# A change to a kernel

A Trainium2 kernel in raw Bass. Each change is traced through the code before it is run; then its result is given, and at the end why.

## The inputs

From the reference program:

~~~python
D_MODEL = 1024
BATCH = 1
SEQ = 256
DEPTH = 1
DEC_BATCH = 8
DEC_SEQ = 8
PAST_LEN = 2048
PAGE_SIZE = 128
CHUNK = 128
A_GROUPS = 8
A_GROUP_DIM = D_MODEL // 8
A_WIDTH = A_GROUPS * A_GROUP_DIM
POOL_WINDOWS = (2, 4, 8, 16)
POOL_GROUPS = len(POOL_WINDOWS)
POOL_GROUP_DIM = D_MODEL // 8
POOL_WIDTH = POOL_GROUPS * POOL_GROUP_DIM
POOL_HIST = max(POOL_WINDOWS) - 1
MEM_LEN = 256
MEM_HEADS = 4
MEM_HEAD_DIM = D_MODEL // 8
MEM_WIDTH = MEM_HEADS * MEM_HEAD_DIM
N_BRANCHES = 3
OFF_P = 2 * A_WIDTH
OFF_Q = OFF_P + POOL_WIDTH
OFF_G = OFF_Q + MEM_WIDTH
C_IN = OFF_G + N_BRANCHES * D_MODEL
N_EXPERTS = 32
TOP_K = 4
D_FF = D_MODEL
SWIGLU_LIMIT = 7.0
SWIGLU_ALPHA = 1.702
EXPERT_BLOCK = 128
LN_EPS = 1e-5
DN_ALPHA = (2 * DEPTH) ** 0.25
DN_BETA = (8 * DEPTH) ** -0.25
kernel_name = 'gated_hybrid_chunkmlp_pool_memattn_moe'
~~~

The reference program's inputs, by name, type and shape:

~~~text
x_prompt: float32 [1, 256, 1024]
x_sample: float32 [8, 8, 1024]
state_pool: float32 [1, 8, 15, 512]
cache_mem_k: float32 [1, 8, 256, 4, 128]
cache_mem_v: float32 [1, 8, 256, 4, 128]
mem_prompt: float32 [1, 256, 1024]
w_in: float32 [1, 1024, 6144]
b_in: float32 [1, 6144]
ln_v_g: float32 [1, 1024]
ln_v_b: float32 [1, 1024]
w_s: float32 [1, 8, 128, 128]
b_s: float32 [1, 8, 128]
w_a_out: float32 [1, 1024, 1024]
w_pool: float32 [1, 4, 128, 128]
ls_pool: float32 [1, 512]
w_b_out: float32 [1, 512, 1024]
w_mk: float32 [1, 1024, 512]
w_mv: float32 [1, 1024, 512]
w_m_out: float32 [1, 512, 1024]
w_o: float32 [1, 1024, 1024]
ln1_g: float32 [1, 1024]
ln1_b: float32 [1, 1024]
w_r: float32 [1, 1024, 32]
b_r: float32 [1, 32]
w1: float32 [1, 32, 1024, 2048]
b1: float32 [1, 32, 2048]
w2: float32 [1, 32, 1024, 1024]
b2: float32 [1, 32, 1024]
ln2_g: float32 [1, 1024]
ln2_b: float32 [1, 1024]
~~~

## The kernel

This version passes the check below. Parts that the changes do not touch are left out, as marked.

~~~python
from contextlib import ExitStack
import concourse.bass as bass
from concourse import mybir
F32 = mybir.dt.float32
F32R = mybir.dt.float32r
BF16 = mybir.dt.bfloat16
I32 = mybir.dt.int32
ALU = mybir.AluOpType
ACT = mybir.ActivationFunctionType
AX = mybir.AxisListType
P = 128
D = 1024
KD = D // P
HALF = D // 2
SEQ, NB, LS = 256, 8, 8
T = SEQ + NB * LS
ROWS = [128, 128, 64]
# ... lines 18 to 21 left out
NE, TOPK = 32, 4
CAP = 64
PASSES = T // CAP
SCALE = float(P) ** -0.5
# ... lines 26 to 69 left out
TILES = {key: n for n, key in enumerate(head_tiles())}
# ... lines 71 to 79 left out
def build(nc, a, o):
    ctx = ExitStack()
    with ctx:
        def sem(name):
            return ctx.enter_context(nc.semaphore(name))
# ... lines 85 to 90 left out
        def at(name, shape, off, dt=F32):
            return nc.alloc_sbuf_tensor_at(name, shape, dt, offset=off)
# ... lines 93 to 123 left out
        x_lo = at("x_lo", [P, 3, D], rC, F32R)
        rD = region(10240)
        xT_hi = at("xT_hi", [P, KD, T], rD, F32R)
# ... lines 127 to 133 stand in the diff
        mkT = at("mkT", [P, HEADS, MEM], rE + 8192)
        kTs = at("kTs", [P, NB, 2, MEM], rE)
        QSTEP = NB * LS + LS
# ... lines 137 to 139 left out
        b2x = at("b2x", [3 * NE, D], rE + 8192)
        x_hi = at("x_hi", [P, 3, D], rE, F32R)
# ... lines 142 to 165 left out
        xg = at("xg", [P, KD, 2, CAP], rJ)
# ... lines 167 to 179 left out
        ident = small("ident", [P, P])
# ... lines 181 to 187 left out
        selcol = small("selcol", [3 * NE, NE + 2])
        sel = small("sel", [3 * NE, 2, CAP], BF16)
# ... lines 190 to 198 left out
        gb1 = small("gb1", [P, 2, KD])
# ... lines 200 to 226 left out
        ps = ctx.enter_context(nc.psum_tensor("ps", [P, 8, 512], F32))
        slot_full = [sem(f"slot_full{i}") for i in range(HR)]
        big_full = [sem(f"big_full{i}") for i in range(BIGS)]
        spare_full = sem("spare_full")
        slot_free = sem("slot_free")
        bank_full = [sem(f"bank_full{i}") for i in range(8)]
        bank_free = [sem(f"bank_free{i}") for i in range(8)]
        x_in = [sem(f"x_in{tt}") for tt in range(3)]
        bias_in, vparam_in, const_in, ws_in, hist_in, ln_in, b1_in, b2_in = (sem(n) for n in (
            "bias_in", "vparam_in", "const_in", "ws_in", "hist_in", "ln_in", "b1_in", "b2_in"))
        cv_out, mkv_out, pout_out, hist_out, y_out = (sem(n) for n in (
            "cv_out", "mkv_out", "pout_out", "hist_out", "y_out"))
        consts, ops_pool, ops_dve = sem("consts"), sem("ops_pool"), sem("ops_dve")
        first_low = sem("first_low")
        w_high, w_low, x_high, mem_high, a_high, a_low, o_high, yb_high, h_high = (sem(n) for n in (
            "w_high", "w_low", "x_high", "mem_high", "a_high", "a_low", "o_high", "yb_high", "h_high"))
        gb1_in, ones_ready, wr_ready, quad_sum_ready = (sem(n) for n in ("gb1_in", "ones_ready", "wr_ready", "quad_sum_ready"))
        v_norm, wsT_ready, a_ready = (sem(n) for n in ("v_norm", "wsT_ready", "a_ready"))
        var_ready, std_ready, rstd_ready = sem("var_ready"), sem("std_ready"), sem("rstd_ready")
        sm_max, sm_done, qmask_ready, d_ready, h_added = (sem(n) for n in (
            "sm_max", "sm_done", "qmask_ready", "d_ready", "h_added"))
        norm2_ready = sem("norm2_ready")
        x1_left, x1_right, y_left, y_right, right_normal = (sem(n) for n in (
            "x1_left", "x1_right", "y_left", "y_right", "right_normal"))
        lg_ready, ge_ready, mask_ready, ebias_ready, npass_ready = (sem(n) for n in (
# ... lines 252 to 259 stand in the diff
            "sg_ready", "act_ready", "act_turned", "actT_ready"))
        last_done, last_added = sem("last_done"), sem("last_added")
        y_done, y_left_out, y_right_out, part_done, part_added = (sem(n) for n in (
            "y_done", "y_left_out", "y_right_out", "part_done", "part_added"))
        def bank(*key):
            return ps[:, TILES[key] % 8, :]
# ... lines 266 to 271 left out
        def copied(*key):
            return bank_free[TILES[key] % 8], TILES[key] // 8 + 1
# ... lines 274 to 295 left out
        BIAS = {k: v // P for k, v in OFF.items()}
        LS_COL = 48
# ... lines 298 to 308 left out
            return wcols(a[w], 256 * i)
        block = ctx.enter_context(nc.Block())
        def gate_used(n):
            return copied("wa", n) if n < KD else (h_added, n - KD + 1)
        GB, LB, XG, AT, YB, O0, ST = 0, 1, 2, 4, 5, 6, 7
        PAIRS = NE // 2
        LAST_PARTS = (4, 0, 1, 2, 3)
        LAST_BANKS = (AT, ST, YB, XG, O0)
        UP_PARTS = [(GB, 0), (GB, 1), (LB, 0), (LB, 1)]
        def norm_half(link, buf, tt, side, g, b):
            r, c = slice(0, ROWS[tt]), slice(HALF * side, HALF * side + HALF)
            v = buf[r, tt, c]
            link(nc.vector.scalar_tensor_tensor(out=v, in0=v, scalar=mv[r, tt, 0:1], in1=g[r, c],
# ... lines 322 to 327 stand in the diff
                 bank("x1T", tt, h)[:, 0:4 * m].rearrange("p (k t) -> p k t", k=4)).then_inc(*frees("x1T", tt, h))
        @block.sync
        def _(sp):
# ... lines 331 to 378 left out
            sp.wait_ge(ebias_ready, 1)
# ... lines 380 to 396 left out
            passes = sp.value_load(npass[0:1, 0:1], min_val=1, max_val=PASSES)
# ... lines 398 to 404 left out
            for h in range(2):
                sp.dma_start(o["y_s"][:, HALF * h:HALF * h + HALF], y2[64 * h:64 * h + 64, :]).then_inc(y_out, 16)
# ... lines 407 to 409 left out
            for h in range(2):
                sp.wait_ge(y_left, 3 + h)
                sp.dma_start(o["y_p"][P:2 * P, HALF * h:HALF * h + HALF],
                             yacc[:, 1, HALF * h:HALF * h + HALF]).then_inc(y_out, 16)
            sp.wait_ge(y_out, 80)
        @block.gpsimd
        def _(pool):
# ... lines 417 to 425 left out
            select(ident[:, :], ALU.not_equal, 1.0, 0, [[-1, P]], 1).then_inc(consts, 1)
# ... lines 427 to 442 left out
            pool.iota(slotj_i[:, :], [[1, CAP]], base=1, channel_multiplier=0).then_inc(consts, 1)
# ... lines 444 to 464 left out
            pool.tensor_tensor(channels(ring_lo[:, 0, :], 1), channels(ring[:, 0, :], 1),
                               channels(w_hi[:, 0, :], 1).bitcast(F32), ALU.subtract).then_inc(w_low, 1)
            lows(*SPLITS[at_v + 1:at_mk])
            pool.wait_ge(*copied("ws", 0))
            pool.wait_ge(*copied("ws", 1))
# ... lines 470 to 477 left out
            for m in range(2):
                pool.wait_ge(*copied("mv", m))
            pool.dma_start(o["mv"].rearrange("(m p) c -> p m c", m=2), mvp[:, :, :]).then_inc(mkv_out, 16)
            for m in range(2):
                pool.wait_ge(*copied("mkp", m))
            pool.dma_start(o["mk"].rearrange("(m p) c -> p m c", m=2), mkp[:, :, :]).then_inc(mkv_out, 16)
            lows(*SPLITS[at_gate:at_gate + 2])
            pool.wait_ge(*copied("pout", 0))
# ... lines 486 to 503 left out
            def right_half(nth, buf, tt, g, b):
                r, c = slice(0, ROWS[tt]), slice(HALF, D)
                pool.wait_ge(right_normal, nth)
                link(pool.tensor_tensor(buf[r, tt, c], buf[r, tt, c], g[r, c], ALU.mult))
                return pool.tensor_tensor(buf[r, tt, c], buf[r, tt, c], b[r, c], ALU.add)
            pool.wait_ge(*full(*last_use("wo", 3)))
            for tt in (2, 0):
                r = slice(0, ROWS[tt])
# ... lines 512 to 519 stand in the diff
            pool.wait_ge(pout_out, 32)
            pool.wait_ge(hist_out, 16)
        @block.scalar
        def _(act):
# ... lines 524 to 527 left out
            def high(*key):
# ... lines 529 to 532 left out
                act.copy(w_hi[:, i % 2, :], slot(*key)).then_inc(w_high, 1)
            def high_after(*key):
                high(*SPLITS[SPLITS.index(key) + 2])
            for k in range(KD):
                act.wait_ge(*full("xT", k))
                act.copy(xT_hi[:, k, :], bank("xT", k)[:, 0:T]).then_inc(x_high, 1)
# ... lines 539 to 544 left out
            def normal_right(nth, buf, tt, done):
                r = slice(0, ROWS[tt])
                act.wait_ge(rstd_ready, nth)
                act.activation(buf[r, tt, HALF:D], buf[r, tt, HALF:D], ACT.Identity, bias=shift[r, tt:tt + 1],
                               scale=rstd[r, tt:tt + 1]).then_inc(done, 1)
            act.wait_ge(*copied("bias", 0))
            for c in range(KD):
                act.wait_ge(*full("v", c))
                act.activation(vT[:, c, :], bank("v", c)[:, 0:T], ACT.Gelu_apprx_tanh,
                               bias=bT[:, BIAS["v"] + c:BIAS["v"] + c + 1]).then_inc(*frees("v", c))
                if c % 2:
                    high_after("v", c // 2)
            for c in range(KD):
                act.wait_ge(*full("u", c))
                act.activation(uT[:, c, :], bank("u", c)[:, 0:T], ACT.Gelu_apprx_tanh,
                               bias=bT[:, BIAS["u"] + c:BIAS["u"] + c + 1]).then_inc(*frees("u", c))
# ... lines 561 to 574 left out
            for g in range(GA):
                act.wait_ge(a_ready, g + 1)
                act.copy(aT_hi[:, g, :], uT[:, g, :]).then_inc(a_high, 1)
# ... lines 578 to 580 left out
            for i in range(2):
                act.wait_ge(*full("mkp", i))
                act.copy(mkp[:, i, :], bank("mkp", i)).then_inc(*frees("mkp", i))
            for h in range(HEADS):
                act.wait_ge(*full("q", h))
                act.activation(qT[:, h, :], bank("q", h)[:, 0:T], ACT.Identity,
                               bias=bT[:, BIAS["q"] + h:BIAS["q"] + h + 1]).then_inc(*frees("q", h))
                if h % 2:
                    high_after("q", h // 2)
            for g in range(PG):
                act.wait_ge(*full("p", g))
                act.activation(pcur[:, g, :], bank("p", g)[:, 0:T], ACT.Identity,
                               bias=bT[:, BIAS["p"] + g:BIAS["p"] + g + 1]).then_inc(*frees("p", g))
            for h in range(HEADS):
                act.wait_ge(sm_max, h + 1)
                for lt in range(2):
                    j = 2 * h + lt
                    ins = act.activation(Pp[:, h, lt, :], bank("sc", h)[:, lt * MEM:(lt + 1) * MEM], ACT.Exp,
                                         bias=nmx[:, j:j + 1], scale=SCALE, accum_out=ssum[:, j:j + 1])
                ins.then_inc(*frees("sc", h))
            for hp in range(2):
# ... lines 602 to 606 left out
                act.activation(Ps[:, hp, :], bank("ss", hp)[:, 0:MEM], ACT.Exp, bias=nmx[:, 8 + hp:9 + hp],
                               scale=SCALE, accum_out=ssum[:, 8 + hp:9 + hp]).then_inc(*frees("ss", hp))
            for kind, h in (("pt", 0), ("pt", 1), ("o", 0), ("pt", 2), ("o", 1), ("pt", 3), ("o", 2), ("o", 3)):
# ... lines 610 to 613 left out
                else:
                    act.copy(oT_hi[:, h, 0:SEQ], bank("o", h)[:, 0:SEQ]).then_inc(o_high, 1)
            act.wait_ge(*full("sv", 0))
            act.copy(sov[:, 0, :], bank("sv", 0)).then_inc(*frees("sv", 0))
            for i in range(2):
                high_after("p", i)
            def gate(kind, c, n):
# ... lines 621 to 623 left out
                act.activation(gbuf[:, n % 4, :], bank(kind, c)[:, 0:T], ACT.Sigmoid,
                               bias=bT[:, BIAS[kind] + c:BIAS[kind] + c + 1]).then_inc(*frees(kind, c))
# ... lines 626 to 630 left out
            for g in range(PG):
                act.wait_ge(*full("yb", g))
                act.activation(ybT_hi[:, g, :], bank("yb", g)[:, 0:T], ACT.Copy,
                               scale=bT[:, LS_COL + g:LS_COL + g + 1]).then_inc(yb_high, 1)
            for gk, wk, first in (("gB", "wb", KD), ("gM", "wm", 2 * KD)):
                for i in range(2):
# ... lines 637 to 642 left out
                    if wk == "wm":
                        for c in range(4 * i, 4 * i + 4):
                            act.wait_ge(h_added, KD + c + 1)
                            act.copy(hT_hi[:, c, :], bank("wm", c)[:, 0:T]).then_inc(h_high, 1)
                    if (wk, i) != ("wm", 0):
                        high_after(wk, i)
            for i in range(2):
                high_after("wo", i)
            def halve(tt):
# ... lines 652 to 658 stand in the diff
            root(5, 0)
            normal_right(5, x, 0, x1_right)
            halve(0)
            root(6, 1)
            normal_right(6, x, 1, x1_right)
            for tt, h in ((2, 0), (2, 1), (1, 1)):
# ... lines 665 to 699 stand in the diff
                    r = slice(64 * h, 64 * h + 64)
                    act.copy(to[r, :], ln2[r, i, HALF * h:HALF * h + HALF]).then_inc(norm2_ready, 1)
            pair(0, 0)
            with act.Fori(1, PAIRS) as i:
                pair(0, i)
            act.wait_ge(npass_ready, 1)
# ... lines 706 to 713 stand in the diff
                        pair(q, i)
            root(7, 2)
            root(8, 0)
            act.wait_ge(rstd_ready, 7)
            act.activation(yacc[:, 0, HALF:D], yacc[:, 0, HALF:D], ACT.Identity, bias=shift[:, 0:1],
                           scale=rstd[:, 0:1]).then_inc(right_normal, 1)
            root(9, 1)
        @block.vector
        def _(dve):
# ... lines 723 to 727 left out
            def moments(tt, parts, nth):
                r = slice(0, ROWS[tt])
                link(dve.bn_aggr(mv[r, tt, :], stats[r, tt, 0:parts, :].rearrange("p c s -> p (c s)")))
                dve.tensor_scalar(rstd[r, tt:tt + 1], mv[r, tt, 1:2], EPS, None, ALU.add).then_inc(var_ready, 1)
# ... lines 732 to 735 left out
            def inverse(tt, nth):
# ... lines 737 to 739 left out
                dve.tensor_scalar(shift[r, tt:tt + 1], mv[r, tt, 0:1], rstd[r, tt:tt + 1], -1.0,
                                  ALU.mult, ALU.mult).then_inc(rstd_ready, 1)
# ... lines 742 to 753 left out
            dve.tensor_tensor(channels(ring_lo[:, 0, :], 0), channels(ring[:, 0, :], 0),
                              channels(w_hi[:, 0, :], 0).bitcast(F32), ALU.subtract).then_inc(first_low, 1)
            dve.wait_ge(*full("bias", 0))
            dve.tensor_copy(bT[:, :], bank("bias", 0)[:, 0:52]).then_inc(*frees("bias", 0))
# ... lines 758 to 778 left out
            for nth, tt in enumerate(TILE_ORDER):
                r = slice(0, ROWS[tt])
                for h in range(2):
                    dve.wait_ge(*copied("vt", tt, h))
# ... lines 783 to 793 left out
            for i in range(4):
                dve.wait_ge(mem_high, i + 1)
                two = slice(2 * i, 2 * i + 2)
                dve.tensor_tensor(memT_lo[:, two, :], bank("mem", i).rearrange("p (k m) -> p k m", k=2),
                                  memT_hi[:, two, :].bitcast(F32), ALU.subtract).then_inc(*frees("mem", i))
            dve.wait_ge(*full("bd", 0))
            dve.tensor_tensor(bd[:, :, :], bank("bd", 0)[0:64, :].rearrange("p (g t) -> p g t", g=GA),
                              bdmask[:, :, :].rearrange("p b t -> p (b t)").unsqueeze(1)
                              .broadcast_to([NB * LS, GA, NB * LS]), ALU.mult).then_inc(*frees("bd", 0))
# ... lines 803 to 807 left out
            for g in range(GA):
# ... lines 809 to 819 left out
                dve.wait_ge(*copied("mix", g))
                dve.wait_ge(*copied("u", g))
                dve.tensor_tensor(uT[:, g, :], uT[:, g, :], tmp, ALU.mult).then_inc(a_ready, 1)
# ... lines 823 to 908 left out
            for g in range(PG):
                dve.wait_ge(*copied("p", g))
# ... lines 911 to 933 left out
            for c in range(KD):
                dve.wait_ge(*full("wa", c))
                dve.wait_ge(*copied("gA", c))
# ... lines 937 to 960 left out
            for g, w in (("gB", "wb"), ("gM", "wm")):
# ... lines 962 to 964 left out
                for c in range(KD):
                    dve.wait_ge(*full(w, c))
                    dve.wait_ge(*copied(g, c))
                    if g == "gB":
                        dve.tensor_tensor(gbuf[:, c % 4, :], bank(w, c)[:, 0:T], gbuf[:, c % 4, :], ALU.mult)\
                           .then_inc(*frees(w, c))
                        dve.wait_ge(*copied(w, c))
                        dve.tensor_tensor(hT[:, c, :], hT[:, c, :], gbuf[:, c % 4, :], ALU.add).then_inc(h_added, 1)
# ... lines 973 to 975 left out
                    dve.tensor_tensor(h, h, hT[:, c, :], ALU.add).then_inc(h_added, 1)
# ... lines 977 to 981 left out
            dve.tensor_tensor(brb[:, :], bank("rb", 0)[:, 0:NE], brb[:, :], ALU.add).then_inc(*frees("rb", 0))
            for s, tt in TOKEN_ORDER:
# ... lines 984 to 990 left out
                if (s, tt) == (0, 0):
                    dve.wait_ge(b1_in, 48)
                    three_parts(b1s, b1x).then_inc(ebias_ready, 1)
                dve.wait_ge(*copied("wo", s, tt))
# ... lines 995 to 1009 left out
            dve.wait_ge(*copied("rb", 0))
            for tt in TILE_ORDER:
                r = slice(0, ROWS[tt])
                dve.wait_ge(*full("rt", tt))
                dve.tensor_tensor(lg[r, tt, :], bank("rt", tt)[r, 0:NE], brb[r, :], ALU.add).then_inc(*frees("rt", tt))
                dve.wait_ge(*copied("rt", tt))
# ... lines 1016 to 1021 left out
            for tt in range(3):
                ins = dve.tensor_tensor_scan(ceq[:, tt, :], eq[:, tt, :], zeros32[:, :], nsel[:, tt:tt + 1],
                                             ALU.add, ALU.add)
            link(ins)
            link(dve.scalar_tensor_tensor(out=eq[:, :, :], in0=ceq[:, :, :], scalar=float(TOPK), in1=eq[:, :, :],
                                          op0=ALU.is_le, op1=ALU.mult))
# ... lines 1028 to 1035 stand in the diff
            rk = bank("rank", 0)[:, 0:4 * NE].rearrange("p (t e) -> p t e", t=4)
            dve.wait_ge(*full("rank", 0))
            dve.scalar_tensor_tensor(out=slotv[:, 0:2, 0:NE], in0=rk[:, 0:2, :], scalar=1.0, in1=mask[:, 0:2, :],
                                     op0=ALU.add, op1=ALU.mult)
            dve.scalar_tensor_tensor(out=slotv[0:64, 2, 0:NE], in0=rk[0:64, 2, :], scalar=1.0,
                                     in1=mask[0:64, 2, :], op0=ALU.add, op1=ALU.mult)
            dve.tensor_reduce(cmax[:, 0:1], rk[0:1, 3, :], AX.X, ALU.max).then_inc(*frees("rank", 0))
            dve.wait_ge(*copied("rank", 0))
            def picks(i):
                two = bass.ds(2 * i, 2)
                dve.tensor_tensor(pick[:, 0:2, :, :],
                                  slotj[:, :].unsqueeze(1).unsqueeze(1).broadcast_to([P, 2, 2, CAP]),
                                  slotv[:, 0:2, two].unsqueeze(3).broadcast_to([P, 2, 2, CAP]), ALU.is_equal)
# ... lines 1049 to 1057 stand in the diff
                dve.tensor_copy(ypair[row:row + CAP, HALF:D], ps[CAP:2 * CAP, YB, :]).then_inc(y_right_out, 1)
            def total(t):
                return y2 if t == 4 else yacc[:, t // 2, HALF * (t % 2):HALF * (t % 2) + HALF]
            def add_part(m, t):
                dve.wait_ge(part_done, 5 * m + t + 1)
# ... lines 1063 to 1069 stand in the diff
                        r = slice(0, ROWS[tt])
                        ins = dve.tensor_scalar(pickg[r, tt, par, :], slotj[r, :],
                                                slotv[r, tt, bass.ds(2 * i + par, 1)],
                                                gates[r, tt, bass.ds(2 * i + par, 1)], ALU.is_equal, ALU.mult)
                ins.then_inc(pickg_ready, 1)
                if first:
                    dve.wait_ge(x_split, 2)
                    dve.wait_ge(last_split, 2)
# ... lines 1078 to 1087 left out
                for par in range(2):
                    e = 2 * n + par
                    dve.wait_ge(up_done, e + 1)
                    dve.tensor_scalar(gm[:, :], ps[:, GB, :], SW_LIMIT, None, ALU.min).then_inc(gm_ready, 1)
# ... lines 1092 to 1095 left out
                    dve.scalar_tensor_tensor(out=act_s[:, :], in0=lin[:, :], scalar=1.0, in1=sg[:, :],
                                             op0=ALU.add, op1=ALU.mult).then_inc(act_ready, 1)
                    choose(2 * i + par + 2, par)
                    if par == 0:
                        if not first:
                            add_part(n - 1, 4)
                        right_output(e, 0)
                dve.wait_ge(pickT_turned, n + 1)
                dve.tensor_copy(pickT[:, :], ps[:, ST, 0:T]).then_inc(pickT_ready, 1)
# ... lines 1105 to 1118 stand in the diff
            link(dve.tensor_reduce(gsum[:, :], ge[:, :, :], AX.X, ALU.add))
            link(dve.reciprocal(gsum[:, :], gsum[:, :]))
            link(dve.tensor_tensor(gates[:, :, 0:NE], ge[:, :, :], gsum[:, :].unsqueeze(2).broadcast_to([P, 3, NE]),
                                   ALU.mult))
            pair(0, 0, first=True)
            with dve.Fori(1, PAIRS) as i:
                pair(0, i)
# ... lines 1126 to 1132 stand in the diff
                    dve.wait_ge(slots_moved, q)
                    picks(0)
                    with dve.Fori(0, PAIRS) as i:
                        pair(q, i)
            def last_add(t):
                nth = LAST_PARTS.index(t) + 1
                dve.wait_ge(last_done, nth)
                dve.tensor_tensor(total(t), ps[:, LAST_BANKS[t], :], total(t), ALU.add).then_inc(last_added, 1)
# ... lines 1141 to 1162 left out
            dve.scalar_tensor_tensor(out=y2, in0=y2, scalar=rstd[:, 2:3], in1=b2ln[:, :],
                                     op0=ALU.mult, op1=ALU.add).then_inc(y_left, 1)
# ... lines 1165 to 1170 left out
        def _(pe):
            def opens(*key):
                if TILES[key] >= 8:
                    pe.wait_ge(bank_free[TILES[key] % 8], TILES[key] // 8)
                return bank(*key)
            def contract(out, pairs):
                last = len(pairs) - 1
                for k, (lhsT, rhs) in enumerate(pairs):
                    ins = pe.matmul(out, lhsT, rhs, start=(k == 0), stop=(k == last))
                return ins
            def to_channels(kind, c, rhs, nk=KD):
# ... lines 1182 to 1186 left out
                for step, (w, x_part) in enumerate(((hi, 0), (hi, 1), (lo, 0))):
# ... lines 1188 to 1191 left out
                    for k in range(nk):
                        if (kind, c) == ("v", 0) and step < 2:
                            pe.wait_ge(*((x_high, k + 1), copied("xT", k))[step])
# ... lines 1195 to 1197 left out
            def to_tokens(kind, srcT, high):
# ... lines 1199 to 1202 left out
                for s, tt in TOKEN_ORDER:
# ... lines 1204 to 1206 left out
                    for j, sj in enumerate(ss):
# ... lines 1208 to 1211 left out
                        for n, (step, k) in enumerate(order):
                            if k == 0:
                                pe.wait_ge(w_high if step < 2 else w_low, SPLITS.index((kind, sj)) + 1)
                            if (s, tt) == (0, 0):
                                pe.wait_ge(*(copied("wm", k) if step == 1 else (high, k + 1)))
# ... lines 1217 to 1230 left out
            pe.transpose(opens("bias", 0)[:, 0:52], brow[:, :], ident[0:52, 0:52]).then_inc(*fills("bias", 0))
# ... lines 1232 to 1234 left out
            for tt in TILE_ORDER:
                for h in range(2):
                    out, m = opens("vt", tt, h), ROWS[tt]
                    for k in range(4):
                        pe.wait_ge(*copied("v", 4 * h + k))
# ... lines 1240 to 1332 left out
            for kind, h in (("pt", 0), ("pt", 1), ("o", 0), ("pt", 2), ("o", 1), ("pt", 3), ("o", 2), ("o", 3)):
# ... lines 1334 to 1341 left out
                else:
                    pe.wait_ge(*copied("pt", h))
                    for m in range(2):
                        pe.wait_ge(*copied("mv", m))
# ... lines 1346 to 1353 left out
            for hp in range(2):
                pe.wait_ge(*copied("pst", hp))
# ... lines 1356 to 1370 left out
            for i in range(2):
                pe.wait_ge(*copied("sv", i))
# ... lines 1373 to 1376 left out
            for g in range(PG):
                pe.wait_ge(*copied("p", g))
# ... lines 1379 to 1392 left out
            for gk, wk, rhs in (("gB", "wb", ybT), ("gM", "wm", oT)):
                for i in range(2):
                    for c in range(4 * i, 4 * i + 4):
                        to_channels(gk, c, xT)
                    for key in (("yb", c) for c in range(PG)) if wk == "wb" else (
                            ("o", 0), ("o", 1), ("o", 2), ("o", 3), ("so", 0), ("so", 1)):
                        pe.wait_ge(*copied(*key))
# ... lines 1400 to 1406 left out
            def keep_clock(out, n):
                for _ in range(n):
                    pe.matmul(out[:, 0:P], ident[:, :], ident[:, :], start=True, stop=True)
            for tt in TILE_ORDER:
                m, nth = ROWS[tt], TILE_ORDER.index(tt) + 1
                for h in range(2):
                    out = opens("x1T", tt, h)
                    pe.wait_ge((x1_left, x1_right)[h], nth)
                    for k in range(4):
                        c = HALF * h + 2 * P * (k // 2)
                        every_other = x[0:m, tt, c:c + 2 * P].rearrange("s (p k) -> s k p", k=2)[:, k % 2, :]
                        ins = pe.transpose(out[:, m * k:m * k + m], every_other, ident[0:m, 0:m])
                    ins.then_inc(*fills("x1T", tt, h))
            for part, tiles in enumerate(((2, 0), (1,))):
                cols = QUAD_COLS[part]
                out = opens("quad", part)
                for tt in tiles:
                    for h in range(2):
                        pe.wait_ge(*copied("x1T", tt, h))
# ... lines 1426 to 1429 left out
                ins.then_inc(*fills("quad", part))
            pe.wait_ge(quad_sum_ready, 1)
            for tt in TILE_ORDER:
                out = opens("rt", tt)
                pe.wait_ge(*copied("quad", 1 if tt == 1 else 0))
# ... lines 1435 to 1437 left out
            keep_clock(out, 6)
            pe.wait_ge(mask_ready, 1)
            for tt in range(4):
                m = ROWS[tt] if tt < 3 else P
                pairs = [(ones[0:ROWS[j], 0:m], mask[0:ROWS[j], j, :]) for j in range(tt)]
                if tt < 3:
# ... lines 1444 to 1465 stand in the diff
                    pe.matmul(ps[CAP * hh:CAP * hh + CAP, b, :], sel[:, par, :], b1s[:, 512 * p:512 * p + 512],
                              start=True, stop=False)
            def part(out, t):
                tt, dh = t // 2, t % 2
                if tt < 2:
                    return pe.matmul(out, pickT[:, P * tt:P * tt + P], ypair[:, HALF * dh:HALF * dh + HALF],
# ... lines 1472 to 1476 left out
            def combine_part(m, t):
# ... lines 1478 to 1483 left out
                part(ps[:, O0 + t % 2, :], t).then_inc(part_done, 1)
            def pair(q, i, first=False):
                n = q * PAIRS + i
# ... lines 1487 to 1499 stand in the diff
                            for dh in range(2):
                                pe.matmul(ps[CAP * dh:CAP * dh + CAP, YB, :], sel[:, par, :],
                                          b2s[:, 512 * dh:512 * dh + 512], start=True, stop=False)
                        if kk == 0:
                            pe.wait_ge(big_full[w1_big], 16 * (e + 1))
                        for p, (b, hh) in enumerate(UP_PARTS):
                            ins = pe.matmul(ps[CAP * hh:CAP * hh + CAP, b, :], xg[:, k, par, :],
                                            big[:, w1_big, SLOT * kk + 512 * p:SLOT * kk + 512 * p + 512],
                                            start=False, stop=(k == KD - 1))
                        if kk == 1:
# ... lines 1510 to 1522 stand in the diff
                        ins = pe.transpose(ps[:, AT, P * c:P * c + P], every_fourth, ident[:, :])
                    ins.then_inc(act_turned, 1)
                    if par == 1:
                        pe.wait_ge(pickg_ready, n + 1)
                        if not first:
# ... lines 1528 to 1535 left out
                    for j in range(2):
# ... lines 1537 to 1545 left out
                        w = w.rearrange("p (k n) -> p k n", k=4)
                        for kk in range(4):
                            for dh in range(2):
                                ins = pe.matmul(ps[CAP * dh:CAP * dh + CAP, YB, :], actT[:, kk, j, :],
# ... lines 1550 to 1565 stand in the diff
            pe.wait_ge(npass_ready, 1)
# ... lines 1567 to 1577 stand in the diff
            pe.wait_ge(y_left_out, passes * NE)
# ... lines 1579 to 1585 stand in the diff
        'ln1_b', 'w_r', 'b_r', 'w1', 'b1', 'w2', 'b2', 'ln2_g', 'ln2_b']
_OUTS = [('y_p', (SEQ, D), (1, SEQ, D)), ('y_s', (NB * LS, D), (NB, LS, D)),
         ('pool_p', (HIST, 512), (1, 1, HIST, 512)), ('pool_s', (NB, HIST, 512), (1, NB, HIST, 512)),
         ('mk', (MEM, 512), (1, 1, MEM, HEADS, P)), ('mv', (MEM, 512), (1, 1, MEM, HEADS, P)),
         ('cv', (NB * LS, D), (1, NB, LS, D))]
# ... lines 1591 to 1596 left out
    arrays, ins, outs = {}, {}, {}
# ... lines 1598 to 1601 left out
        ins[name] = nc.dram_tensor(f"in_{name}", v.shape, _mybir.dt.from_np(v.dtype), kind="ExternalInput").ap()
# ... lines 1603 to 1607 left out
~~~

## The check

Each version is built for the chip and then run in the instruction-level simulator with its race detector on. The run must end, and the outputs must be finite and agree with the reference within bounds. A version can fail by a data race, a semaphore race, a deadlock, NaN or inf, wrong values, a read of memory that it has not written, or a refusal by the build. The simulator fills memory that was never written with NaN and refuses most reads of bytes that still belong to an earlier tile. The race detector takes semaphore waits and drains, with what follows from them, as order. Queue order serves between TensorE's matmuls and transposes, except in the row-tile case below; on another engine it does not order a compute instruction's write after an earlier compute instruction's read, whatever the distance. It also counts as data races, when nothing orders them, two engines on one PSUM bank and 32-partition quadrant, reads included; two matmuls from different row tiles of one tiling mode into one bank and quadrant; and two Pool instructions in which different Q7 cores both read or both write the same 16 partitions, the cores being counted from each operand's start partition. A wait on an engine's compute instruction covers its earlier compute instructions. Most reads of SBUF or PSUM bytes last written under another tensor's name are refused, padding included.

## Change 1, to the kernel above

~~~diff
--- before.py
+++ after.py
@@ -127,7 +127,6 @@
         x1T = at("x1T", [P, KD, T], rD)
         pick = at("pick", [P, 3, 2, CAP], rD, F32R)
         pickg = at("pickg", [P, 3, 2, CAP], rD + 1536)
-        xrow = at("xrow", [P, D], rD + 3072)
         rE = region(23040)
         bvb = at("bvb", [P, 2, D], rE)
         memT_hi = at("memT_hi", [P, KD, MEM], rE + 12288, F32R)
@@ -252,8 +251,8 @@
             "lg_ready", "ge_ready", "mask_ready", "ebias_ready", "npass_ready"))
         slots_moved, pick_ready, sel_ready, pickg_ready, pickT_turned, pickT_ready = (sem(n) for n in (
             "slots_moved", "pick_ready", "sel_ready", "pickg_ready", "pickT_turned", "pickT_ready"))
-        x_halved, x_split, last_split, rows_done, rows_copied = (sem(n) for n in (
-            "x_halved", "x_split", "last_split", "rows_done", "rows_copied"))
+        x_halved, x_split, last_split, xg_first = (sem(n) for n in (
+            "x_halved", "x_split", "last_split", "xg_first"))
         xg_done, xg_ready, up_done, gm_ready, lin_ready = (sem(n) for n in (
             "xg_done", "xg_ready", "up_done", "gm_ready", "lin_ready"))
         sg_ready, act_ready, act_turned, actT_ready = (sem(n) for n in (
@@ -322,6 +321,10 @@
                                                 op0=ALU.subtract, op1=ALU.mult))
             return nc.vector.scalar_tensor_tensor(out=v, in0=v, scalar=rstd[r, tt:tt + 1], in1=b[r, c],
                                                   op0=ALU.mult, op1=ALU.add)
+        def by_pair(v):
+            return v.rearrange("s (j p k) -> s j k p", p=P, k=2)
+        def by_chunk(v):
+            return v.rearrange("s (j k p) -> s j k p", p=P, k=2)
         def turned(copy, tt, h):
             m = ROWS[tt]
             copy(x1T[:, 4 * h:4 * h + 4, ROUTER_COL[tt]:ROUTER_COL[tt] + m],
@@ -512,8 +515,8 @@
                 pool.wait_ge(x_halved, TILE_ORDER.index(tt) + 1)
                 if tt == 0:
                     pool.wait_ge(x1_left, 3)
-                pool.tensor_tensor(x_lo[r, tt, :], x[r, tt, :], x_hi[r, tt, :].bitcast(F32), ALU.subtract)\
-                    .then_inc(x_split, 1)
+                pool.tensor_tensor(by_chunk(x_lo[r, tt, :]), by_pair(x[r, tt, :]),
+                                   by_chunk(x_hi[r, tt, :]).bitcast(F32), ALU.subtract).then_inc(x_split, 1)
             right_half(1, yacc, 0, ln2[:, 0, :], ln2[:, 1, :]).then_inc(y_right, 1)
             pool.wait_ge(cv_out, 16)
             pool.wait_ge(mkv_out, 32)
@@ -652,7 +655,7 @@
                 r = slice(0, ROWS[tt])
                 act.wait_ge(x1_left, TILE_ORDER.index(tt) + 1)
                 act.wait_ge(x1_right, TILE_ORDER.index(tt) + 1)
-                act.copy(x_hi[r, tt, :], x[r, tt, :]).then_inc(x_halved, 1)
+                act.copy(by_chunk(x_hi[r, tt, :]), by_pair(x[r, tt, :])).then_inc(x_halved, 1)
             root(4, 2)
             normal_right(4, x, 2, x1_right)
             halve(2)
@@ -665,35 +668,34 @@
                 act.wait_ge(*full("x1T", tt, h))
                 turned(act.copy, tt, h)
             halve(1)
-            def rows_gathered(g, h):
-                act.wait_ge(rows_done, 2 * g + h + 1)
-                act.copy(xrow[:, HALF * h:HALF * h + HALF], ps[:, XG + h, :]).then_inc(rows_copied, 1)
+            def spread(k):
+                return act.activation(xg[:, k, :, :].rearrange("p e c -> p (e c)"),
+                                      ps[:, XG + k // 4, P * (k % 4):P * (k % 4) + P], ACT.Identity,
+                                      bias=gb1[:, 1, k:k + 1], scale=gb1[:, 0, k:k + 1])
             def gathered(g, h):
-                act.wait_ge(xg_done, 2 * g + h + 1)
+                act.wait_ge(xg_done, 2 * g + h + 2)
                 for k in range(4 * h, 4 * h + 4):
-                    ins = act.activation(xg[:, k, :, :].rearrange("p e c -> p (e c)"),
-                                         ps[:, XG + h, P * (k % 4):P * (k % 4) + P], ACT.Identity,
-                                         bias=gb1[:, 1, k:k + 1], scale=gb1[:, 0, k:k + 1])
+                    ins = spread(k)
                 ins.then_inc(xg_ready, 1)
             def pair(q, i):
                 for par in range(2):
                     e = (q * NE + 2 * i) + par
                     act.wait_ge(gm_ready, e + 1)
                     act.activation(sg[:, :], gm[:, :], ACT.Silu, scale=SW_ALPHA).then_inc(sg_ready, 1)
-                    rows_gathered(q * (PAIRS + 1) + i + 1, par)
                     act.wait_ge(act_turned, e + 1)
                     act.activation(actT[:, :, :, :], ps[:, AT, :].rearrange("p (c h s) -> p c h s", c=4, h=2),
                                    ACT.Copy, scale=1.0 / SW_ALPHA).then_inc(actT_ready, 1)
                     if par == 1:
-                        gathered(q * (PAIRS + 1) + i + 1, 0)
+                        for h in range(2):
+                            gathered(q * (PAIRS + 1) + i + 1, h)
                     act.wait_ge(y_done, e + 1)
                     act.copy(ypair[CAP * par:CAP * par + CAP, 0:512], ps[0:CAP, YB, :]).then_inc(y_left_out, 1)
-                gathered(q * (PAIRS + 1) + i + 1, 1)
-            for h in range(2):
-                rows_gathered(0, h)
-                gathered(0, h)
+            for j in range(2):
+                act.wait_ge(xg_done, j + 1)
+                spread(2 * j + 1).then_inc(xg_ready, 1)
             act.wait_ge(lg_ready, 1)
             act.activation(ge[:, :, :], ge[:, :, :], ACT.Exp).then_inc(ge_ready, 1)
+            gathered(0, 1)
             act.wait_ge(ln_in, 64)
             for i, to in enumerate((g2s, b2ln)):
                 for h in range(2):
@@ -706,8 +708,6 @@
             passes = act.value_load(npass[0:1, 0:1], min_val=1, max_val=PASSES)
             with act.If(passes > 1):
                 with act.Fori(1, passes) as q:
-                    for h in range(2):
-                        rows_gathered(q * (PAIRS + 1), h)
                     for h in range(2):
                         gathered(q * (PAIRS + 1), h)
                     with act.Fori(0, PAIRS) as i:
@@ -1028,8 +1028,13 @@
             dve.tensor_tensor(mask[:, :, :], gt[:, :, :], eq[:, :, :], ALU.add).then_inc(mask_ready, 1)
             def last_lower(h):
                 c = slice(HALF * h, HALF * h + HALF)
-                dve.tensor_tensor(x_lo[:, 1, c], x[:, 1, c], x_hi[:, 1, c].bitcast(F32), ALU.subtract)\
-                   .then_inc(last_split, 1)
+                dve.tensor_tensor(by_chunk(x_lo[:, 1, c]), by_pair(x[:, 1, c]), by_chunk(x_hi[:, 1, c]).bitcast(F32),
+                                  ALU.subtract).then_inc(last_split, 1)
+            def choose(e, par):
+                dve.tensor_copy(sel[:, par, :], selcol[:, bass.ds(e, 1)].broadcast_to([3 * NE, CAP]))\
+                   .then_inc(sel_ready, 1)
+            for par in range(2):
+                choose(par, par)
             dve.wait_ge(x_halved, 3)
             last_lower(0)
             dve.wait_ge(mask_ready, 1)
@@ -1049,9 +1054,6 @@
                 dve.tensor_tensor(pick[0:64, 2, :, :], slotj[0:64, :].unsqueeze(1).broadcast_to([64, 2, CAP]),
                                   slotv[0:64, 2, two].unsqueeze(2).broadcast_to([64, 2, CAP]), ALU.is_equal)\
                    .then_inc(pick_ready, 1)
-            def choose(e, par):
-                dve.tensor_copy(sel[:, par, :], selcol[:, bass.ds(e, 1)].broadcast_to([3 * NE, CAP]))\
-                   .then_inc(sel_ready, 1)
             def right_output(e, par):
                 row = CAP * par
                 dve.wait_ge(y_done, e + 1)
@@ -1063,7 +1065,7 @@
                 dve.tensor_tensor(total(t), ps[:, O0 + t % 2, :], total(t), ALU.add).then_inc(part_added, 1)
             def pair(q, i, first=False):
                 n = q * PAIRS + i
-                dve.wait_ge(rows_done, 2 * (q * (PAIRS + 1) + i + 1))
+                dve.wait_ge(xg_done, 2 * (q * (PAIRS + 1) + i + 1) + 1)
                 picks(i + 1)
                 for par in range(2):
                     for tt in range(3):
@@ -1105,14 +1107,17 @@
                 right_output(2 * n + 1, 1)
             dve.wait_ge(pout_out, 32)
             picks(0)
-            for par in range(2):
-                choose(par, par)
             last_lower(1)
             dve.tensor_tensor(ge[:, :, :], lg[:, :, :], top8[:, :, 0:1].broadcast_to([P, 3, NE]), ALU.subtract)\
                .then_inc(lg_ready, 1)
             link(dve.tensor_scalar(late[:, :], thr[:, :], cmax[:, 0:1], None, ALU.is_lt))
             link(dve.tensor_reduce(cmax[:, 1:2], late[:, :], AX.X, ALU.add))
             dve.tensor_scalar(npass[:, :], cmax[:, 1:2], 1.0, None, ALU.add).then_inc(npass_ready, 1)
+            for j in range(2):
+                dve.wait_ge(xg_done, j + 1)
+                dve.tensor_scalar(xg[:, 2 * j, :, :].rearrange("p e c -> p (e c)"),
+                                  ps[:, XG, 2 * P * j:2 * P * j + P], gb1[:, 0, 2 * j:2 * j + 1],
+                                  gb1[:, 1, 2 * j:2 * j + 1], ALU.mult, ALU.add).then_inc(xg_first, 1)
             dve.wait_ge(npass_ready, 1)
             dve.wait_ge(ge_ready, 1)
             link(dve.tensor_tensor(ge[:, :, :], ge[:, :, :], mask[:, :, :], ALU.mult))
@@ -1126,7 +1131,7 @@
             passes = dve.value_load(npass[0:1, 0:1], min_val=1, max_val=PASSES)
             with dve.If(passes > 1):
                 with dve.Fori(1, passes) as q:
-                    dve.wait_ge(rows_done, q * (2 * PAIRS + 2))
+                    dve.wait_ge(xg_done, q * (2 * PAIRS + 2) + 1)
                     dve.tensor_scalar(slotv[:, 0:2, 0:NE], slotv[:, 0:2, 0:NE], -float(CAP), None, ALU.add)
                     dve.tensor_scalar(slotv[0:64, 2, 0:NE], slotv[0:64, 2, 0:NE], -float(CAP), None, ALU.add)\
                        .then_inc(slots_moved, 1)
@@ -1444,22 +1449,16 @@
                     pairs.append((upper[0:m, 0:m], mask[0:m, tt, :]))
                 ins = contract(out[0:m, NE * tt:NE * tt + NE], pairs)
             ins.then_inc(*fills("rank", 0))
-            for key, n in TILES.items():
-                if n >= len(TILES) - 8:
-                    pe.wait_ge(*copied(*key))
-            def gather_rows(g, h):
+            def gather_chunks(g, k0, k1):
+                for k in range(k0, k1):
+                    ins = contract(ps[:, XG + k // 4, P * (k % 4):P * (k % 4) + P],
+                                   [(part[0:ROWS[tt], tt, P * k:P * k + P],
+                                     pick[0:ROWS[tt], tt, :, :].rearrange("p e s -> p (e s)"))
+                                    for tt in range(3) for part in (x_hi, x_lo)])
+                return ins
+            def gather(g, h):
                 pe.wait_ge(pick_ready, g + 1)
-                contract(ps[:, XG + h, :],
-                         [(pick[0:ROWS[tt], tt, :, :].rearrange("p e s -> p (e s)"),
-                           part[0:ROWS[tt], tt, HALF * h:HALF * h + HALF])
-                          for tt in range(3) for part in (x_hi, x_lo)]).then_inc(rows_done, 1)
-            def gather_turn(g, h):
-                pe.wait_ge(rows_copied, 2 * g + h + 1)
-                for k in range(4):
-                    c = HALF * h + 2 * P * (k // 2)
-                    every_other = xrow[:, c:c + 2 * P].rearrange("s (p k) -> s k p", k=2)[:, k % 2, :]
-                    ins = pe.transpose(ps[:, XG + h, P * k:P * k + P], every_other, ident[:, :])
-                ins.then_inc(xg_done, 1)
+                gather_chunks(g, 4 * h, 4 * h + 4).then_inc(xg_done, 1)
             def up_bias(n, par):
                 pe.wait_ge(sel_ready, 2 * n + par + 1)
                 for p, (b, hh) in enumerate(UP_PARTS):
@@ -1487,13 +1486,14 @@
                 g = q * (PAIRS + 1) + i
                 for par in range(2):
                     e = 2 * n + par
-                    if par == 0:
-                        pe.wait_ge(xg_ready, 2 * g + 1)
+                    if par == 0 and not first:
+                        pe.wait_ge(xg_ready, 2 * g + 3)
                     for k in range(KD):
+                        if par == 0 and first and k < 5:
+                            pe.wait_ge(*((xg_first, 1), (xg_ready, 1), (xg_first, 2), (xg_ready, 2),
+                                         (xg_ready, 3))[k])
                         w1_big, kk = EXPERT_BIGS[k // 2], k % 2
                         if k == KD // 2:
-                            if par == 0:
-                                pe.wait_ge(xg_ready, 2 * g + 2)
                             if par == 1:
                                 pe.wait_ge(y_left_out, e)
                                 pe.wait_ge(y_right_out, e)
@@ -1510,13 +1510,12 @@
                             ins.then_inc(slot_free if k < KD - 1 else up_done, 1)
                         if par == 0 and not first and 1 <= k <= 4:
                             combine_part(n - 1, k - 1)
-                        if par == 0 and first and k == 0:
-                            gather_turn(0, 1)
-                    gather_rows(g + 1, par)
+                        if par == 0 and first and k == 1:
+                            pe.wait_ge(last_split, 2)
+                            gather_chunks(0, 4, 8).then_inc(xg_done, 1)
+                    gather(g + 1, par)
                     if par == 0 and not first:
                         combine_part(n - 1, 4)
-                    if par == 1:
-                        gather_turn(g + 1, 0)
                     pe.wait_ge(act_ready, e + 1)
                     for c in range(4):
                         every_fourth = act_s[:, :].rearrange("s (p k) -> s k p", k=4)[:, c, :]
@@ -1550,16 +1549,18 @@
                                                 w[:, kk, 512 * dh:512 * dh + 512], start=False,
                                                 stop=(j == 1 and kk == 3))
                         ins.then_inc(slot_free if j == 0 else y_done, 1)
-                gather_turn(g + 1, 1)
-            keep_clock(ps[:, XG, :], 2)
+            last_eight = {n % 8: key for key, n in TILES.items() if n >= len(TILES) - 8}
+            for b in (GB, LB):
+                pe.wait_ge(*copied(*last_eight[b]))
+            pe.wait_ge(ebias_ready, 1)
+            up_bias(0, 0)
+            for b in range(LB + 1, 8):
+                pe.wait_ge(*copied(*last_eight[b]))
             pe.wait_ge(x_split, 2)
             pe.wait_ge(last_split, 1)
-            gather_rows(0, 0)
-            pe.wait_ge(ebias_ready, 1)
-            up_bias(0, 0)
-            gather_turn(0, 0)
-            pe.wait_ge(last_split, 2)
-            gather_rows(0, 1)
+            pe.wait_ge(pick_ready, 1)
+            gather_chunks(0, 0, 2).then_inc(xg_done, 1)
+            gather_chunks(0, 2, 4).then_inc(xg_done, 1)
             pair(0, 0, first=True)
             with pe.Fori(1, PAIRS) as i:
                 pair(0, i)
@@ -1567,11 +1568,9 @@
             passes = pe.value_load(npass[0:1, 0:1], min_val=1, max_val=PASSES)
             with pe.If(passes > 1):
                 with pe.Fori(1, passes) as q:
-                    pe.wait_ge(xg_ready, q * (2 * PAIRS + 2))
+                    pe.wait_ge(xg_ready, q * (2 * PAIRS + 2) + 1)
                     for h in range(2):
-                        gather_rows(q * (PAIRS + 1), h)
-                    for h in range(2):
-                        gather_turn(q * (PAIRS + 1), h)
+                        gather(q * (PAIRS + 1), h)
                     with pe.Fori(0, PAIRS) as i:
                         pair(q, i)
             pe.wait_ge(pickT_ready, passes * PAIRS)
@@ -1579,7 +1578,7 @@
             pe.wait_ge(y_right_out, passes * NE)
             for t in LAST_PARTS:
                 if LAST_BANKS[t] == XG:
-                    pe.wait_ge(xg_ready, passes * (2 * PAIRS + 2))
+                    pe.wait_ge(xg_ready, passes * (2 * PAIRS + 2) + 1)
                 part(ps[:, LAST_BANKS[t], :], t).then_inc(last_done, 1)
 _INS = ['x_prompt', 'x_sample', 'state_pool', 'cache_mem_k', 'cache_mem_v', 'mem_prompt', 'w_in', 'b_in', 'ln_v_g',
         'ln_v_b', 'w_s', 'b_s', 'w_a_out', 'w_pool', 'ls_pool', 'w_b_out', 'w_mk', 'w_mv', 'w_m_out', 'w_o', 'ln1_g',
~~~

### Trace

1. The hunks in order.
- `xrow` is removed from region rD at offset 3072.
- Semaphores `rows_done` and `rows_copied` go; `xg_first` comes.
- `by_pair` and `by_chunk` are new views of a row of `x`, `x_hi`, `x_lo`.
- Pool writes `x_lo` for tiles 2 and 0 through these views (`x_split`).
- ACT `halve` writes `x_hi` through them (`x_halved`).
- ACT: `spread(k)` writes one chunk of `xg` from bank `XG + k // 4`; `gathered` waits `2 * g + h + 2`; a prelude runs `spread(1)` and `spread(3)`; `gathered(0, 1)` follows `ge_ready`.
- ACT's later passes lose `rows_gathered`.
- DVE: `last_lower` uses the views, `choose(0, 0)` and `choose(1, 1)` move earlier, and `pair` waits on `xg_done`.
- DVE: two new `tensor_scalar` reads of bank XG write `xg` chunks 0 and 2 (`xg_first`).
- DVE's later-pass wait becomes `xg_done, q * (2 * PAIRS + 2) + 1`.
- PE: `gather_chunks` and `gather` replace `gather_rows` and `gather_turn`; the waits in `pair` change; the prelude is reordered with `last_eight`; the later passes and the last wait gain 1.

2. Do the new views keep the channels right? `by_pair` reads source channel 256j + 2p + k; `by_chunk` places it at 256j + 128k + p. Chunk 2j + k therefore holds channels 256j + 2p + k, which is what the removed `every_other` slices selected: `c = HALF*h + 2P*(k//2)`, step 2, offset `k % 2`. For `last_lower(h)` the slice is 512 wide and starts at 512h, so j has 2 values and the chunks are 4h to 4h+3. Writers of `x_hi` and `x_lo` agree with the new reader `part[0:ROWS[tt], tt, P * k:P * k + P]`. Each view has a partition and three free dims, all inside one row.

3. The new matmul: stationary is [tokens, 128 channels], moving is `pick` [tokens, 128], output [128 channels, 128 slots]. That is the layout the old transpose produced. Both operands are F32R, the stationary has at most 128 columns, and the output is 128 fp32 columns in one bank. Four chunks share a bank, each with `start=True` on its first product. They are opened one after another, each group finished before the next begins; the Trainium skill's PSUM page says a start clears bits and keeps data, so finished chunks survive.

4. Semaphore counts with PAIRS = 16. `xg_done`: prelude 1 and 2, then 3 from `gather_chunks(0, 4, 8)`, then `gather(1, 0)` gives 4 and `gather(1, 1)` gives 5. `gathered(1, 0)` waits 2+0+2 = 4, `gathered(1, 1)` waits 5. `xg_ready`: 1, 2 from `spread(1)` and `spread(3)`, 3 from `gathered(0, 1)`, 4 and 5 for g = 1; PE at g = 1 waits 2+3 = 5. At g = 8 it waits 19. After pass 0 the last gather is g = 16, giving 2*16+3 = 35; the pass-1 waits are 34+1 = 35. The counts close.

5. Does any engine wait for ever in the prelude? PE needs `ebias_ready`, `sel_ready` 1, `x_split` 2, `last_split` 1 and `pick_ready` 1. DVE issues `choose`, `last_lower(0)` and `picks(0)` before it waits on `xg_done`, and `lg_ready` also precedes that wait. ACT waits `xg_done` 1 and 2, then `lg_ready`. In `pair(0, 0, first=True)` PE takes `xg_first` 1 at k = 0 and `xg_ready` 1 at k = 1, then `last_split` 2, which DVE has already given. ACT then receives `xg_done` 3 and gives `xg_ready` 3 for k = 4. No cycle shows.

6. `picks(i + 1)` overwrites `pick`. DVE waits `xg_done` at 3 for i = 0, which is after both halves of gather 0 have finished, and at 2g+3 in general. That overwrite is ordered.

7. The removed wait loop over the last eight tiles: `last_eight` maps each bank to its key, GB and LB are waited first, then banks 2 to 7. All eight are waited before the gather. `up_bias(0, 0)` touches only banks 0 and 1, so the early issue is covered.

8. New DVE operands: `ps` is the only PSUM tensor input, `gb1` columns are two fp32 pointer scalars, and the output is SBUF. This is legal. Whether DVE waits on `gb1_in` lies in lines left out.

9. Bank XG in the prelude. PE issues `gather_chunks(0, 0, 2).then_inc(xg_done, 1)` and at once `gather_chunks(0, 2, 4).then_inc(xg_done, 1)`. For k = 0 to 3, `XG + k // 4` is bank 2 each time: columns 0–255, then 256–511. Is there a wait between the two? None; six matmuls per chunk, twelve in the second call, run straight on.
At `xg_done` = 1, DVE passes `dve.wait_ge(xg_done, j + 1)` with j = 0 and reads `ps[:, XG, 0:128]` on all 128 partitions. PE is free to be writing bank 2, columns 256–511, in the same four quadrants. Nothing orders that read against these matmuls: `xg_first` 1 is waited by PE only later, inside `pair`.

10. ACT at `xg_done` = 1 runs `spread(1)`, which reads bank 2, columns 128–255. This too overlaps PE's second call. It is also unordered against DVE's read of bank 2: both wait only on `xg_done` 1, with no semaphore between them. At j = 1, `spread(3)` and DVE's chunk 2 read meet in bank 2 again. Could disjoint columns excuse this? The skill's PSUM page says a collision goes by bank and quadrant, whatever the address, and reads against reads count.

11. Other places. The steady loop is cleaner: bank 2 is finished at `xg_done` 2g+2, after which PE writes bank 3, and only ACT reads either. PE's rewrite for the next g comes after `xg_ready` 2g+3. In `pair(0, 0)`, `gather_chunks(0, 4, 8)` writes bank 3 only, so it adds no conflict with the prelude readers.

12. Weighing: layout, counts and progress hold on the printed lines. The prelude puts TensorE, VectorE and ScalarE on bank 2 in the same quadrants with nothing ordering them. DVE against ACT is unordered on every schedule, and PE against both readers as well. The forecast is a data race on a PSUM bank, met at the first gather.

Verdict before the run: it fails with a data race (chance of passing: 4 in 100).

### Result

The version failed with a data race.

~~~text
PsumBankConflict: PSUM bank conflict (core 0): DVE READ(ps) and the earlier PE WRITE(ps) both use PSUM bank 2, partitions 0-31, and nothing orders them: the earlier instruction is PE instruction #2375 and engine DVE is only synchronized with PE instructions through #2365.
Prior Instruction I-5501 :  PE Matmult out=[dt.float32@ps_set+1408:[[4096, 128], [1, 128]]] in=[dt.float32r@pick_74_set+128:[[384, 128], [1, 128]], dt.float32r@x_lo_71_set+1408:[[3072, 128], [1, 128]]] start_tensor_calc=False stop_tensor_calc=False tile_size=(128, 128) tile_position=(0, 0) 
Current Instruction I-1992 : DVE TensorScalarPtr wait:S[xg_done]>=1 out=[dt.float32@xg_110_set:[[1024, 128], [1, 128]]] in=[dt.float32@ps_set+1024:[[4096, 128], [1, 128]], dt.float32@gb1_141_set:[[16, 128], [1, 1]], dt.float32@gb1_141_set+8:[[16, 128], [1, 1]]] op0=AluOpType.mult reverse0=False op1=AluOpType.add reverse1=False apply_transpose=False is_tensor_scalar_addr=False is_scalar_tensor_tensor=False is_tensor_tensor_scan=False negate_second_output=False  update:S[xg_first]++1
~~~

## Trying a fix

Steps 9 and 10 found this: DVE I-1992, released by `xg_done` 1, reads bank 2 while PE I-5501 of the second call writes it. A repair must separate the PE, DVE and ACT accesses; giving chunks 2 and 3, read by ACT alone, bank `AT` keeps the split.

~~~diff
--- before.py
+++ after.py
@@ -669,7 +669,7 @@
                 turned(act.copy, tt, h)
             halve(1)
-            def spread(k):
+            def spread(k, base=XG):
                 return act.activation(xg[:, k, :, :].rearrange("p e c -> p (e c)"),
-                                      ps[:, XG + k // 4, P * (k % 4):P * (k % 4) + P], ACT.Identity,
+                                      ps[:, base + k // 4, P * (k % 4):P * (k % 4) + P], ACT.Identity,
                                       bias=gb1[:, 1, k:k + 1], scale=gb1[:, 0, k:k + 1])
             def gathered(g, h):
@@ -691,7 +691,7 @@
                     act.wait_ge(y_done, e + 1)
                     act.copy(ypair[CAP * par:CAP * par + CAP, 0:512], ps[0:CAP, YB, :]).then_inc(y_left_out, 1)
-            for j in range(2):
-                act.wait_ge(xg_done, j + 1)
-                spread(2 * j + 1).then_inc(xg_ready, 1)
+            act.wait_ge(xg_done, 2)
+            for k in range(2, 4):
+                spread(k, AT).then_inc(xg_ready, 1)
             act.wait_ge(lg_ready, 1)
             act.activation(ge[:, :, :], ge[:, :, :], ACT.Exp).then_inc(ge_ready, 1)
@@ -1114,9 +1114,9 @@
             link(dve.tensor_reduce(cmax[:, 1:2], late[:, :], AX.X, ALU.add))
             dve.tensor_scalar(npass[:, :], cmax[:, 1:2], 1.0, None, ALU.add).then_inc(npass_ready, 1)
-            for j in range(2):
-                dve.wait_ge(xg_done, j + 1)
-                dve.tensor_scalar(xg[:, 2 * j, :, :].rearrange("p e c -> p (e c)"),
-                                  ps[:, XG, 2 * P * j:2 * P * j + P], gb1[:, 0, 2 * j:2 * j + 1],
-                                  gb1[:, 1, 2 * j:2 * j + 1], ALU.mult, ALU.add).then_inc(xg_first, 1)
+            dve.wait_ge(xg_done, 1)
+            for k in range(2):
+                dve.tensor_scalar(xg[:, k, :, :].rearrange("p e c -> p (e c)"),
+                                  ps[:, XG, P * k:P * k + P], gb1[:, 0, k:k + 1],
+                                  gb1[:, 1, k:k + 1], ALU.mult, ALU.add).then_inc(xg_first, 1)
             dve.wait_ge(npass_ready, 1)
             dve.wait_ge(ge_ready, 1)
@@ -1450,7 +1450,7 @@
                 ins = contract(out[0:m, NE * tt:NE * tt + NE], pairs)
             ins.then_inc(*fills("rank", 0))
-            def gather_chunks(g, k0, k1):
+            def gather_chunks(g, k0, k1, base=XG):
                 for k in range(k0, k1):
-                    ins = contract(ps[:, XG + k // 4, P * (k % 4):P * (k % 4) + P],
+                    ins = contract(ps[:, base + k // 4, P * (k % 4):P * (k % 4) + P],
                                    [(part[0:ROWS[tt], tt, P * k:P * k + P],
                                      pick[0:ROWS[tt], tt, :, :].rearrange("p e s -> p (e s)"))
@@ -1491,5 +1491,5 @@
                     for k in range(KD):
                         if par == 0 and first and k < 5:
-                            pe.wait_ge(*((xg_first, 1), (xg_ready, 1), (xg_first, 2), (xg_ready, 2),
+                            pe.wait_ge(*((xg_first, 1), (xg_first, 2), (xg_ready, 1), (xg_ready, 2),
                                          (xg_ready, 3))[k])
                         w1_big, kk = EXPERT_BIGS[k // 2], k % 2
@@ -1561,5 +1561,5 @@
             pe.wait_ge(pick_ready, 1)
             gather_chunks(0, 0, 2).then_inc(xg_done, 1)
-            gather_chunks(0, 2, 4).then_inc(xg_done, 1)
+            gather_chunks(0, 2, 4, AT).then_inc(xg_done, 1)
             pair(0, 0, first=True)
             with pe.Fori(1, PAIRS) as i:
~~~

PE fills bank 2 and then bank 4; DVE alone reads bank 2 and ACT alone bank 4. PE rewrites bank 2 after `xg_first` 2 and bank 4 after `xg_ready` 3. All semaphore totals stay. The last-eight waits already cover bank 4. The chief risk is a fault hidden by the first: DVE's order after the `gb1` load, or after earlier users of the bytes of `xg`, rests on left-out lines. A pass is more likely than not. Chance of passing: 80 in 100.

The patched version passed the check.

The run confirms that splitting chunks 0 to 3 between bank XG and bank AT cures the fault without an added wait; the patched version was not run on a chip. The forecast's doubt about `gb1` and the earlier users of `xg` rested on left-out lines, and the check found no fault there. Given up is ACT's start at the first increment: it now waits for `xg_done` 2. No other printed place needs mending.

## Why change 1 failed

The rule comes from the check and from the Trainium skill's PSUM page: two engines on one PSUM bank and quadrant need an order, whatever the columns, reads included. Before the change ACT alone read the gathered rows and their turned chunks from PSUM, and each increment came after PE's last write to the bank until ACT had read it. A chip would be harmed when the accesses overlap: that page gives `PSUM_COLLISION`, status 1004 and wrong data for the reader.

The trace in hindsight. Step 9 decided it, and the message names its pair. The recounts of steps 3 and 4 hold, and the totals are the same in the patched version: 4 and 5 for g = 1, 19 at g = 8, 35 after pass 0. Step 10's second fault, ACT against DVE in bank 2, is real by the check's rule but was not reported; the patched version does not have it, since DVE alone reads bank 2 and ACT alone bank 4 in the prelude. Step 8 left `gb1_in` to left-out lines; the patched version reads `gb1` on DVE for chunks 0 and 1 and passes, so the check finds that load ordered. It also keeps the `by_pair` and `by_chunk` views and the `last_eight` waits, which bears out steps 2 and 7.

To carry over. When a change splits a PSUM gather so that readers start on its first part, compute the bank of every part and check that no other engine reads or writes that bank and quadrant unordered with TensorE's writes to the rest. Two reading engines need an order, or separate banks or quadrants, too.
